# A change to a kernel

A Trainium2 kernel in raw Bass. Each change is traced through the code before it is run; then its result is given, and at the end why.

## The inputs

From the reference program:

~~~python
D_MODEL = 1024
BATCH = 1
SEQ = 512
DEPTH = 1
GRID_W = 64
CTX_LEN = 256
HG_HEADS = 4
HG_DK = 128
HG_DV = 128
HG_KEY = HG_HEADS * HG_DK
HG_VAL = HG_HEADS * HG_DV
HG_CHUNK = 64
ATT_HEADS = 8
ATT_KV_HEADS = 2
ATT_HEAD_DIM = 64
ATT_GROUPS = ATT_HEADS // ATT_KV_HEADS
ATT_Q = ATT_HEADS * ATT_HEAD_DIM
ATT_KV = ATT_KV_HEADS * ATT_HEAD_DIM
Q_BLOCK = 128
ROPE_AXIS_DIM = ATT_HEAD_DIM // 2
ROPE_THETA = 10000.0
N_EXPERTS = 16
EC_CAPACITY_FACTOR = 2
EXPERT_FF = 1024
IN_SPLITS = (HG_KEY, HG_KEY, HG_KEY, HG_VAL, HG_VAL, ATT_Q, ATT_KV, ATT_KV, D_MODEL, D_MODEL)
IN_COLS = 3 * HG_KEY + 2 * HG_VAL + ATT_Q + 2 * ATT_KV + 2 * D_MODEL
N_MOD = 6
NORM_EPS = 1e-6
HEAD_DIM = 64
N_ATTN_HEADS = 8
N_KV_GROUPS = 2
HEADS_PER_GROUP = N_ATTN_HEADS // N_KV_GROUPS
ATTN_WIDTH = N_ATTN_HEADS * HEAD_DIM
CONV_WIDTH = D_MODEL - ATTN_WIDTH
KV_WIDTH = N_KV_GROUPS * HEAD_DIM
N_BRANCH = 3
CMP_BLOCK = 32
CMP_STRIDE = 16
CMP_HIDDEN = 4 * HEAD_DIM
SEL_BLOCK = 64
WINDOW = 512
def setup_inputs(seed=0):
    out = dict(first_inputs(seed))
    for name, value in second_inputs(seed + 1).items():
        if name != "x":
            out[name + "_2"] = value
    return out
def setup_inputs(seed=0):
    import zlib
    import numpy as np
    out = dict(_drawn_inputs(seed))
    spreads = {}
    factors = {'ctx': 4.917,
     'b_mod': 3.23,
     'hg_norm_g': 3.653,
     'q_norm_g': 8.0,
     'k_norm_g': 8.0,
     'g_mix_norm_2': 3.026,
     'g_q_2': 8.0,
     'g_k_2': 8.0,
     'b_cmp1_2': 8.0,
     'b_cmp2_2': 30.916,
     'g_out_2': 4.507,
     'g_ffn_norm_2': 4.195}
    for name, (base, spread) in spreads.items():
        noise = np.random.default_rng([zlib.crc32(name.encode()), seed]).standard_normal(out[name].shape)
        drawn = base * np.exp(spread * noise) if base else spread * noise
        out[name] = __import__('jax').numpy.asarray(drawn.astype(out[name].dtype))
    for name, factor in factors.items():
        out[name] = (out[name] * factor).astype(out[name].dtype)
    return out
~~~

## The kernel

This version passes the check below. Parts that the changes do not touch are left out, as marked.

~~~python
import itertools
from contextlib import ExitStack
import numpy as np
import concourse.bass as bass
from concourse import mybir
F32 = mybir.dt.float32
F32R = mybir.dt.float32r
U8 = mybir.dt.uint8
U32 = mybir.dt.uint32
ALU = mybir.AluOpType
ACT = mybir.ActivationFunctionType
AX = mybir.AxisListType.X
NS = 8
# ... lines 14 to 23 left out
        self.sem, self.n, self.at, self.known, self.total = sem, 0, {}, False, 0
    def up(self, key=None):
        self.n += 1
        if key is not None:
            assert self.at.get(key, self.n) == self.n, key
            self.at[key] = self.n
        return 1
    def also(self, key):
        self.at[key] = self.n
# ... lines 33 to 47 left out
        self.nc, self.at, self.hi = nc, lo, hi
    def take(self, name, shape, dt=F32):
        words = -(-int(np.prod(shape[1:])) * mybir.dt.size(dt) // 4)
        words = -(-words // 8) * 8
        assert self.at + words <= self.hi, (name, self.at + words - self.hi)
        t = self.nc.alloc_sbuf_tensor_at(name, list(shape), dt, offset=BASE + 4 * self.at)
        self.at += words
        return t.ap()
class Ring:
    FIRST = (0, 6, 2, 0, 4, 3)
    ONCE = {7: "gathered", 15: "gathered", 19: "mixed"}
    def __init__(self, tensor, sems, units, more, once):
# ... lines 60 to 62 left out
        self.slots, self.value, self.before, self.free = [], [], [], {}
        at, n, turn, count = 0, 0, 0, [0] * len(self.places)
        holder = [None] * NS + [what for what, _ in more] + [self.ONCE[n] for n in self.ONCE]
        whole, cycle = self.number["gate"], []
        for i, (name, sources, k, width) in enumerate(units):
# ... lines 68 to 77 left out
            else:
                if cycle:
                    at, cycle = (at + turn % (NS + len(more))) % NS, []
                size, top = 1 if k * width <= 2048 else 2, 4 if i < whole else NS
                at = self.FIRST[i] if i < 6 else 0 if at + size > top or i in (6, whole) else at
# ... lines 83 to 85 left out
                at = (at + size) % NS if i > whole else at + size
# ... lines 87 to 97 left out
    def view(self, name):
        i = self.number[name]
        _, _, k, n = self.units[i]
# ... lines 101 to 159 left out
        for _ in range(more):
            next(filler, None)
def program(nc, d, out):
# ... lines 163 to 165 left out
    CONST, KEEP, HT, DYN, END = 16384, 18720, 28448, 34592, 53144
# ... lines 167 to 190 left out
    pT, st = m2.take("pT", [128, 6, 2, 2, 128]), m2.take("st", [128, 2, 6, 2, 2])
# ... lines 192 to 234 left out
    m7 = Area(nc, m6.at, END)
# ... lines 236 to 247 left out
    gat, q2 = m8.take("gat", [128, 4, 24]), m8.take("q2", [128, 4, 512])
# ... lines 249 to 253 left out
    m10 = Area(nc, HT, HT + 2056)
    kT2, slopes = m10.take("kT2", [128, 2, 512]), m10.take("slopes", [128, 8, 128], F32R)
    distR = Area(nc, HT + 4104, DYN).take("distR", [128, 512], F32R)
    m10 = Area(nc, DYN + 5216, END)
# ... lines 258 to 265 stand in the diff
    hdk, tA2 = m10.take("hdk", [128, 256]), m10.take("tA2", [128, 128])
    m11 = Area(nc, HT, END)
    hR3, wR3 = m11.take("hR3", [128, 2, 8, 512], F32R), m11.take("wR3", [128, 2, 2, 1024], F32R)
    xR3, tmp = m11.take("xR3", [128, 2, 8, 512], F32R), m11.take("tmp", [128, 4, 512])
# ... lines 270 to 288 left out
    class Banks:
        def __init__(self, lo, hi):
            self.lo, self.hi, self.at = lo, hi, lo
        def take(self, T, key, freed, n=1):
            b = self.lo if self.at + n > self.hi else self.at
            self.at = b + n if b + n < self.hi else self.lo
            for sem_, value in dict.fromkeys(emptied[i] for i in range(b, b + n) if emptied[i]):
                T.wait_ge(sem_, value)
            emptied[b:b + n] = [freed] * n
            where[key] = b, n
            return bank(key)
    def by_eight(row, q):
        return row.rearrange("t (k p) -> t k p", k=8)[:, :, 64 * q:64 * q + 64]
    def bank(key):
        b, n = where.get(key, (0, 2))
        return PS[:, 512 * b:512 * (b + n)]
# ... lines 305 to 312 left out
    W = Ring(ring, [sem(f"w_slot{i}") for i in range(NS + len(more) + len(once))], weight_units(d), more, once)
# ... lines 314 to 322 left out
    pe_mm, act_hi, dve_lo = signal("pe_mm"), signal("act_hi"), signal("dve_lo")
# ... lines 324 to 326 left out
    pe_sel, act_sel, dve_sel = signal("pe_sel"), signal("act_sel"), signal("dve_sel")
# ... lines 328 to 331 left out
    def col_chunks(name, unit, n_tiles, tiles_of_unit, nk=8):
# ... lines 333 to 362 left out
    def parts(wR, chunks, n):
        _, _, ks, cs, _ = chunks[n]
# ... lines 365 to 367 left out
        at = (n + (chunks is not mix_chunks)) % 2
# ... lines 369 to 374 left out
    def pe(T):
# ... lines 376 to 498 left out
        def attention(pool, last):
            T.wait_ge(*act_in["qT", 3])
            def scores(u):
# ... lines 502 to 504 left out
                for g in range(2):
                    gs = slice(64 * g, 64 * g + 64)
# ... lines 507 to 515 left out
            def values(n):
                b = last.take(T, ("v", n), act_att["o", n])
                T.wait_ge(*act_att["pT", n, 1])
                for c in range(6):
                    for g in range(2):
                        mm = T.matmul(b[64 * g:64 * g + 64, 0:256], avs[:, c, 64 * g:64 * g + 64],
                                      pT[:, c, g].rearrange("p j q -> p (j q)"), start=(c == 0), stop=(c == 5))
                mm.then_inc(pe_att.sem, pe_att.up(("v", n)))
# ... lines 524 to 852 left out
        def second():
            pool = Banks(0, 8)
            for n, (key, *_) in enumerate(sec_chunks):
# ... lines 856 to 872 left out
                else:
# ... lines 874 to 879 left out
                    for i in range(4):
                        for k in range(2):
                            for j, (s, t) in enumerate(TERMS):
# ... lines 883 to 888 left out
        def select():
            early, pool, four = Banks(0, 8), Banks(4, 8), Banks(0, 4)
            T.wait_ge(*dve_sec["qn", 1])
            for i in range(4):
                b = early.take(T, ("q2T", i), act_sel["q2T", i])
                for j in range(4):
                    mm = turn(b[:, 128 * j:128 * j + 128], q2[:, i, 128 * j:128 * j + 128])
                mm.then_inc(pe_sel.sem, pe_sel.up(("q2T", i)))
            for v, src in enumerate((ksw, kww)):
# ... lines 898 to 900 left out
                mm.then_inc(pe_sel.sem, pe_sel.up(("k2T", v)))
            b = early.take(T, "vc2", act_sel["rinv"])
            for k in range(4):
                T.wait_ge(*act_sel["vc2", k])
                T.matmul(b, ones, sq[:, k % 2, :], start=(k == 0), stop=(k == 3)) \
                    .then_inc(pe_sel.sem, pe_sel.up(("vc2", k)))
# ... lines 907 to 914 left out
            mm.then_inc(pe_sel.sem, pe_sel.up("hdk"))
            for v in range(2):
                W.free["cmp", v] = pe_sel["hdk"]
            T.wait_ge(*act_sel["k2T", 1])
# ... lines 919 to 934 stand in the diff
                T.wait_ge(*act_sel["hdk"])
                for hh in range(2):
                    mm = turn(b[:, 128 * hh:128 * hh + 128], hdk[:, 128 * hh:128 * hh + 128])
                mm.then_inc(pe_sel.sem, pe_sel.up("hdn"))
            def compress2():
                T.wait_ge(*act_sel["hdn"])
                for v in range(2):
# ... lines 942 to 946 left out
                    mm.then_inc(pe_sel.sem, pe_sel.up(("kc", v)))
            def compress3():
                b = pool.take(T, "kcT", act_sel["kcT"])
                T.wait_ge(*dve_sel["kcn"])
                turn(b[:, 0:32], kcm[:, 0, :], 32).then_inc(pe_sel.sem, pe_sel.up("kcT"))
            def c_scores(i):
                T.wait_ge(*act_sel["kcT"])
                b = pool.take(T, ("cs", i), dve_sel["cs", i], 2)
                for j in range(4):
                    for g in range(2):
                        gs = slice(64 * g, 64 * g + 64)
                        mm = T.matmul(b[:, 512 * g + 32 * j:512 * g + 32 * j + 32], q2T[gs, j, 128 * i:128 * i + 128],
                                      kcT[gs, :], start=True, stop=True)
                mm.then_inc(pe_sel.sem, pe_sel.up(("cs", i)))
            def c_turn(i):
                b = pool.take(T, ("cpT", i), dve_sel["cpT", i], 2)
                T.wait_ge(*dve_sel["cp", i])
                for h in range(8):
# ... lines 965 to 975 stand in the diff
                i = sel_steps[m][0]
                b = pool.take(T, ("o2", i), dve_sel["mx", i])
                T.wait_ge(*dve_sel["cpT", i])
                for g in range(2):
                    gs = slice(64 * g, 64 * g + 64)
                    T.matmul(b[gs, :], kcm[:, 1, gs], cpT[:, 4 * g:4 * g + 4, :].rearrange("p j q -> p (j q)"),
                             start=True, stop=False)
                for v, vt in enumerate((ksw, kww)):
                    T.wait_ge(*act_sel["pT", m - 1 + v, 1 - v])
                    if v:
                        T.wait_ge(*dve_sel["pT", m, 1])
                    for c in range(i + 1):
                        for g in range(2):
                            mm = T.matmul(b[64 * g:64 * g + 64, :], vt[:, c, 128 + 64 * g:192 + 64 * g],
                                          pT2[v][:, c, g].rearrange("p j q -> p (j q)"), start=False,
                                          stop=(v == 1 and c == i))
                mm.then_inc(pe_sel.sem, pe_sel.up(("o", i)))
            def square2(i):
# ... lines 994 to 997 left out
                mm.then_inc(pe_sel.sem, pe_sel.up(("tot", i)))
# ... lines 999 to 1002 left out
        def ffn():
# ... lines 1004 to 1006 left out
            for n, (key, *_) in enumerate(ffn_chunks):
# ... lines 1008 to 1060 left out
        first, gates, levels, rest = Banks(0, 4), Banks(0, 2), Banks(2, 4), Banks(4, 8)
# ... lines 1062 to 1070 left out
        for _ in zero:
            pass
        both = attention(rest, levels)
        for q in range(3):
            weave([combine(levels, q), prepare(gates, q + 1), modulation(gates, *MODS[q])] +
                  ([head_norms()] if q == 2 else []), both, FILL[q])
        for _ in both:
            pass
        ahead = gate_tiles(rest)
        weave([combine(levels, 3), modulation(gates, *MODS[3])], ahead, (2,))
        for _ in ahead:
# ... lines 1082 to 1092 left out
    def attention_order(scores, scale, turn_p, values):
        for n in range(18):
            if n < 16:
                scores(2 * n)
            if n % 2 and n > 1:
                values(n - 2)
# ... lines 1099 to 1102 left out
                turn_p(n - 1, 0)
            yield
            if 1 <= n < 17:
                turn_p(n - 1, 1)
# ... lines 1107 to 1130 stand in the diff
        for i, (t, name, k) in enumerate(((0, "c", 8), (0, "c_ctx", 8), (0, "norm1_g", 8), (0, "norm2_g", 8),
                                          (0, "final_norm_g", 8), (0, "g_mix_norm_2", 8), (0, "g_out_2", 8),
                                          (0, "g_ffn_norm_2", 8), (0, "b_mod", 48), (0, "hg_norm_g", 4),
                                          (1, "hg_lb_logits", 16), (1, "conv_w_2", 12), (1, "b_cmp1_2", 4),
                                          (1, "pe_cmp_2", 32))):
            src = d[name].rearrange("(r p) -> r p", p=128)
            if first <= i < first + n and name == "g_out_2":
                E.dma_start(rows[at[t]:at[t] + 4, t, :].rearrange("j (g e) -> j g e", g=2),
                            d[name][0:512].rearrange("(g j e) -> j g e", g=2, e=64)).then_inc(done, 16)
                E.dma_start(rows[at[t] + 4:at[t] + 8, t, :], src[4:8]).then_inc(done, 16)
            elif first <= i < first + n:
                E.dma_start(rows[at[t]:at[t] + k, t, :], src).then_inc(done, 16)
            at[t] += k
    def act(A):
        def copy_hi(wR, chunks, n):
            key, unit, ks, cs, _ = chunks[n]
# ... lines 1147 to 1149 left out
            A.copy(parts(wR, chunks, n)[0], W.view(unit)[:, ks, cs]).then_inc(act_hi.sem, act_hi.up(key))
        def inverse_root(to, src, scale, s, key, bias=None):
            A.activation(to, src, ACT.Ln, bias=eps if bias is None else bias, scale=scale).then_inc(s.sem, s.up())
            A.wait_ge(*s.last)
            A.activation(to, to, ACT.Exp, scale=-0.5).then_inc(s.sem, s.up(key))
        def setup():
# ... lines 1156 to 1158 left out
            def squares(tiles, arrived):
                A.wait_ge(arrived, 16)
                for i in tiles:
                    if s.n:
                        A.wait_ge(*s.last)
                    A.activation(sqj, xt[:, i, :], ACT.Square, accum_out=ss[:, i:i + 1]).then_inc(s.sem, s.up(("ss", i)))
# ... lines 1165 to 1167 left out
            def tokens(k):
# ... lines 1169 to 1172 left out
                A.copy(hSt[:, k - 1, :], hT[:, k - 1, 256:768]).then_inc(s.sem, s.up(("hi", k - 1)))
                A.wait_ge(*act_in["hx", k])
                A.copy(hSt[:, k, :], hT[:, k, 256:768]).then_inc(s.sem, s.up(("hi", k)))
# ... lines 1176 to 1189 left out
            A.activation(lbt[:, 1:3, :], lbt[:, 1:3, :], ACT.Exp).then_inc(s.sem, s.up("lb"))
# ... lines 1191 to 1201 left out
        def qkv():
# ... lines 1203 to 1207 left out
            for i in range(4):
                A.wait_ge(*pe_in["aq", i])
                A.copy(aq[:, i, :], bank(("aq", i))).then_inc(s.sem, s.up(("aq", i)))
# ... lines 1211 to 1213 left out
            for i in range(6):
                A.wait_ge(*pe_in["akv", i])
                A.copy(akv[:, i, :], bank(("akv", i))[:, 0:128]).then_inc(s.sem, s.up(("ak", i)))
                A.copy(avs[:, i, :], bank(("akv", i))[:, 128:256]).then_inc(s.sem, s.up(("av", i)))
            copy_hi(wS, first_chunks, 7)
            root("k", 12)
        def turn_keys():
            for i in range(6):
                A.wait_ge(*pe_in["kT", i])
                A.copy(kT[:, 128 * i:128 * i + 128], bank(("kT", i))[:, 0:128]).then_inc(act_in.sem, act_in.up(("kT", i)))
# ... lines 1224 to 1227 left out
        def attention():
            s = act_att
            def scores(u):
# ... lines 1231 to 1234 left out
                for g in range(2):
                    c = A.activation(pb[n % 2][:, g, 384 * kh:384 * kh + 384], bank(("s", u))[:, 512 * g:512 * g + 384], ACT.Exp,
                                     bias=st[:, n % 2, 0, kh, g:g + 1], accum_out=st[:, n % 2, 1, kh, g:g + 1])
                c.then_inc(s.sem, s.up(("e", u)))
            def scale(n):
                A.wait_ge(*dve_att["gap", n])
                A.activation(st[:, n % 2, 3], st[:, n % 2, 3], ACT.Exp).then_inc(s.sem, s.up(("gap", n)))
            def turn_p(n, g):
# ... lines 1243 to 1245 left out
                A.copy(pT[:, :, g, n % 2, :], bank(("t", n, g))[:, 0:768].rearrange("p (c q) -> p c q", q=128)) \
                    .then_inc(s.sem, s.up(("pT", n, g)))
            def values(n):
                i, j = divmod(n, 4)
                A.wait_ge(*pe_att["v", n])
                A.copy(oattT[:, j - 1:j + 1, 128 * i:128 * i + 128],
                       bank(("v", n))[:, 0:256].rearrange("p (j q) -> p j q", j=2)).then_inc(s.sem, s.up(("o", n)))
            yield from attention_order(scores, scale, turn_p, values)
        def mod_rows(j):
            A.wait_ge(*pe_mod["product", j])
            A.wait_ge(*pe_mod["turned", j - 1])
            A.copy(mrow, bank(("mod", j))).then_inc(act_mod.sem, act_mod.up(("row", j)))
        def modulation(wait, js):
# ... lines 1259 to 1265 left out
        def prepare(q):
# ... lines 1267 to 1269 left out
            def gates(h):
# ... lines 1271 to 1276 left out
                for to, sc in ((LF, 1.0), (KK, -1.0)):
                    A.activation(to[:, h, 256:768], b[:, 0:512], ACT.Sigmoid, scale=sc).then_inc(s.sem, s.up())
                    c = A.activation(to[:, h, 0:256], b[:, 512:768], ACT.Sigmoid, scale=sc)
                    c.then_inc(s.sem, s.up(("f", q, h) if to is KK else None))
                if q == 0:
                    copy_hi(wS, first_chunks, 8 + h)
            def query(h):
                if r == 0:
                    A.wait_ge(*pe_scan["q", q, h])
                    A.copy(qhs[hp][:, h, :], bank(("q", q, h))).then_inc(s.sem, s.up(("q", q, h)))
# ... lines 1287 to 1315 left out
            if r == 0:
                A.wait_ge(*dve_scan["l6", q])
                A.activation(LF, LF, ACT.Exp).then_inc(s.sem, s.up(("lf", q)))
# ... lines 1319 to 1362 left out
        def mix():
# ... lines 1364 to 1380 left out
            def after(key):
                if key[0] == "mg":
                    branch_gate(*key[1:])
                elif key[0] == "wb":
                    br, t = key[1:]
                    if br and t >= 5:
                        A.wait_ge(*pe_mm[("mg", 1, 7), 0])
                        for k in (range(5), (5,), (6, 7))[t - 5]:
                            A.wait_ge(*dve_mix["u", 8 + k])
                            A.copy(hR1(0, k), uT[:, k, :]).then_inc(s.sem, s.up(("uR", k)))
                    if br and 1 <= t < 5:
                        for k in (2 * t - 2, 2 * t - 1):
                            A.wait_ge(*pe_mix["xT", k])
                            A.copy(xT[:, k, :], bank(("xT", k))).then_inc(s.sem, s.up(("xT", k)))
# ... lines 1395 to 1397 left out
                    if br == 0 and t == 7:
# ... lines 1399 to 1402 left out
                        for k in range(4):
                            A.copy(aR[0][:, k], oattT[:, k, :]).then_inc(s.sem, s.up(("a2", k)))
# ... lines 1405 to 1441 left out
        def router():
# ... lines 1443 to 1449 left out
            A.activation(lgt, lgt, ACT.Exp).then_inc(s.sem, s.up("lg"))
# ... lines 1451 to 1459 left out
            A.copy(gr, gv[:, ::-1]).then_inc(s.sem, s.up("gr"))
# ... lines 1461 to 1498 left out
        def second():
            s = act_sec
            def after(key):
# ... lines 1502 to 1506 left out
                if key[0] in ("kv", "q", "kw") and key[1] == 6:
# ... lines 1508 to 1520 left out
                    for i in range(4):
# ... lines 1522 to 1525 left out
                        elif key[0] == "q":
                            c = A.activation(q2[:, i, :].rearrange("p (j g e) -> p g j e", g=2, e=64),
                                             b[:, 0:512].rearrange("p (g j e) -> p g j e", g=2, e=64), ACT.Copy, scale=sc)
                        else:
                            A.activation(kww[:, i, :], b[:, 0:256], ACT.Copy, scale=sc).then_inc(s.sem, s.up())
                            c = A.activation(gat[:, i, :], b[:, 256:280], ACT.Sigmoid, scale=sc)
                        c.then_inc(s.sem, s.up((key[0], i)))
            A.wait_ge(*pe_moe["sums", 1])
            for n in range(1, len(sec_chunks) + 1):
                if n < len(sec_chunks):
                    copy_hi(wR2, sec_chunks, n)
                if n == 2:
                    A.wait_ge(*dve_sec["rm"])
                    A.activation(rinv, bank(("sum2", 0))[:, 0:512], ACT.Ln, bias=eps, scale=1.0 / (32 * 1024)) \
# ... lines 1540 to 1543 left out
                    A.activation(cN, cN, ACT.Exp, scale=-0.5).then_inc(s.sem, s.up("cN"))
                    A.activation(rinv, rinv, ACT.Exp, scale=-0.5).then_inc(s.sem, s.up("rinv"))
                after(sec_chunks[n - 1][0])
        def select():
# ... lines 1548 to 1550 left out
            for i in range(4):
                A.wait_ge(*pe_sel["q2T", i])
                A.copy(q2T[:, :, 128 * i:128 * i + 128], bank(("q2T", i)).rearrange("p (j q) -> p j q", j=4)) \
                    .then_inc(s.sem, s.up(("q2T", i)))
            for v in range(2):
                A.wait_ge(*pe_sel["k2T", v])
                A.copy(kT2[:, v, :], bank(("k2T", v))).then_inc(s.sem, s.up(("k2T", v)))
            for k in range(4):
                if k >= 2:
                    A.wait_ge(*pe_sel["vc2", k - 2])
                A.activation(sq[:, k % 2, :], vc[:, k, :], ACT.Square).then_inc(s.sem, s.up(("vc2", k)))
            A.wait_ge(s_k2, 64)
            A.copy(distR, dist).then_inc(s.sem, s.up("dist"))
            A.wait_ge(*pe_sel["vc2", 3])
            inverse_root(rinv, bank("vc2")[:, 0:512], 1.0 / 512, s, "rinv")
# ... lines 1566 to 1578 stand in the diff
                for hh in range(2):
                    for v in range(2):
                        o = 128 * hh + 64 * v
                        c = A.activation(hdn[:, hh, 64 * v:64 * v + 64], bank("hdn")[:, o:o + 64], ACT.Gelu_apprx_tanh,
                                         bias=colB[:, 28 + 2 * v + hh:29 + 2 * v + hh])
# ... lines 1584 to 1587 left out
            def compress3():
                A.wait_ge(*pe_sel["kcT"])
                A.copy(kcT, bank("kcT")[:, 0:32]).then_inc(s.sem, s.up("kcT"))
            def c_exp(i):
# ... lines 1592 to 1605 stand in the diff
                if i < 2:
                    A.wait_ge(*pe_sel["tot", i + 2])
                A.activation(sq[:, i % 2, :], bank(("o2", i)), ACT.Square).then_inc(s.sem, s.up(("sqa", i)))
            def square2(i):
                if i == 0:
                    A.wait_ge(*pe_sel["tot", 0])
# ... lines 1612 to 1622 stand in the diff
                    A.wait_ge(*dve_sel["tot", 1])
                    A.activation(rinv[:, 128:512], rinv[:, 128:512], ACT.Ln).then_inc(s.sem, s.up())
                    A.wait_ge(*s.last)
                    A.activation(rinv[:, 128:512], rinv[:, 128:512], ACT.Exp, scale=-0.5).then_inc(s.sem, s.up("rinv1"))
            def conv_hi(ks):
                for k in ks:
                    A.copy(hR3[:, 0, k - 4], mixT[:, k, :]).then_inc(act_ffn.sem, act_ffn.up(("mR", k)))
            select_order(scores, compress1, compress2, compress3, lambda i: None, c_exp, lambda i: None, lambda i: None,
                         lambda i: None, drain, turn2, values2, square2)
        def ffn():
            s = act_ffn
            for n in range(len(ffn_chunks) + 1):
                if 0 < n < len(ffn_chunks):
                    copy_hi(wR3, ffn_chunks, n)
                if n == 0:
                    A.wait_ge(*dve_sel["n2"])
                    for k in range(4):
                        A.copy(hR3[:, 0, k + 4], mixT[:, k, :]).then_inc(s.sem, s.up(("mR", k)))
                    continue
                key = ffn_chunks[n - 1][0]
                if key[0] == "wo2":
# ... lines 1644 to 1650 left out
                    if t == 7:
                        A.wait_ge(*dve_ffn["mR", 7])
                        for i in range(4):
                            for q in range(2):
# ... lines 1655 to 1658 left out
                                A.copy(xo[:, i, q, :], bank(("xo", i, q))).then_inc(s.sem, s.up(("xo", i, q)))
                elif key[0] == "up":
# ... lines 1661 to 1666 left out
                    A.copy(uR[:, r % 2, 0, j], tmp[:, j, :]).then_inc(s.sem, s.up(("uR", r, j)))
        setup()
        qkv()
        def head_norms():
            for h in range(2):
# ... lines 1672 to 1676 left out
                A.activation(dg, dg, ACT.Exp, scale=-0.5).then_inc(act_scan.sem, act_scan.up(("hn", h)))
# ... lines 1678 to 1681 left out
        def tokens(ks):
            for k in ks:
                A.copy(hR1(0, k), hT[:, k, 256:768]).then_inc(act_mix.sem, act_mix.up(("hR", k)))
# ... lines 1685 to 1719 left out
        for _ in zero:
# ... lines 1721 to 1725 left out
        for _ in both:
# ... lines 1727 to 1735 left out
    def dve(V):
# ... lines 1737 to 1761 left out
        def setup():
# ... lines 1763 to 1785 left out
            def scale(a, z):
                V.wait_ge(*act_in["rms", a])
                V.reciprocal(ss[:, a:z], ss[:, a:z]).then_inc(s.sem, s.up())
                V.wait_ge(*s.last)
                for i in range(a, z):
                    V.tensor_scalar(xt[:, i, :], xt[:, i, :], ss[:, i:i + 1], None, ALU.mult) \
                        .then_inc(s.sem, s.up(("xn", i)))
# ... lines 1793 to 1842 left out
        def head_norm(s, src, nt, nh, gain, scale, t, r, name, act, P=128):
# ... lines 1844 to 1924 left out
            def scale(n):
                neg, total, low, gap, part, r = (st[:, n % 2, x] for x in range(6))
                V.wait_ge(*dve_att["max", 2 * n + 1])
                V.tensor_tensor(low[:, 0, :], neg[:, 0, :], neg[:, 1, :], ALU.min).then_inc(s.sem, s.up())
                V.wait_ge(*s.last)
                V.tensor_tensor(gap, low[:, 0:1, :].broadcast_to([128, 2, 2]), neg, ALU.subtract) \
                    .then_inc(s.sem, s.up(("gap", n)))
                V.wait_ge(*act_att["gap", n])
                V.tensor_tensor(part, gap, total, ALU.mult).then_inc(s.sem, s.up())
                V.wait_ge(*s.last)
                V.tensor_tensor(low[:, 1, :], part[:, 0, :], part[:, 1, :], ALU.add).then_inc(s.sem, s.up())
                V.wait_ge(*s.last)
                V.reciprocal(low[:, 1, :], low[:, 1, :]).then_inc(s.sem, s.up())
                V.wait_ge(*s.last)
                V.tensor_tensor(r, gap, low[:, 1:2, :].broadcast_to([128, 2, 2]), ALU.mult).then_inc(s.sem, s.up())
                V.wait_ge(*s.last)
                for g in range(2):
                    for kh in range(2):
                        p = pb[n % 2][:, g, 384 * kh:384 * kh + 384]
                        V.tensor_scalar(p, p, r[:, kh, g:g + 1], None, ALU.mult).then_inc(s.sem, s.up())
                s.also(("sc", n))
# ... lines 1946 to 2004 left out
        def combine(q):
# ... lines 2006 to 2034 left out
            def scale(l):
                def view(a):
                    return a.rearrange("p h (b u m) -> p h b u m", u=2, m=LEVELS[l])
                xv, kv, qv, yv = (view(a) for a in (Xs[l % 2], KK[:, :, 256:768], qh, Ys[l % 2]))
                a, b = (kv, qv) if r == 0 else (qv, kv)
                V.wait_ge(*act_scan["x", q, l])
                if l >= 2:
                    V.wait_ge(*pe_scan["lv", q, l - 2])
                V.tensor_tensor(yv[:, :, :, 0, :], xv[:, :, :, 0, :], a[:, :, :, 0, :], ALU.mult).then_inc(s.sem, s.up())
                V.tensor_tensor(yv[:, :, :, 1, :], xv[:, :, :, 1, :], b[:, :, :, 1, :], ALU.mult) \
                    .then_inc(s.sem, s.up(("y", q, l)))
            def level(l):
                m = LEVELS[l]
                to = SS.rearrange("p c h (b u m) -> p (c h) b u m", u=2, m=m)[:, :, :, 1 - r, :]
# ... lines 2049 to 2186 left out
        def router():
# ... lines 2188 to 2199 left out
            V.tensor_tensor(lgt, lgt, rinvc.unsqueeze(2).broadcast_to([128, 4, 16]), ALU.mult).then_inc(s.sem, s.up())
            V.wait_ge(*s.last)
            V.tensor_tensor(lgt, lgt, crow.unsqueeze(1).broadcast_to([128, 4, 16]), ALU.add).then_inc(s.sem, s.up())
            V.wait_ge(*s.last)
            V.tensor_reduce(lst[:, 0, :], lgt, AX, ALU.max).then_inc(s.sem, s.up())
# ... lines 2205 to 2208 left out
            V.tensor_reduce(lst[:, 1, :], lgt, AX, ALU.add).then_inc(s.sem, s.up())
            V.wait_ge(*s.last)
            V.reciprocal(lst[:, 2, :], lst[:, 1, :]).then_inc(s.sem, s.up())
# ... lines 2212 to 2352 left out
        def select():
# ... lines 2354 to 2357 left out
            for v in range(2):
                for g in range(2):
                    source = shA[:, 2 * v + g, :].rearrange("p (i l) -> p i l", l=16)
                    for half in range(2):
                        src = source[:, half:half + 31, :].rearrange("p i (l u) -> p l u i", u=2)[:, :, 0, :]
                        pe_ = colB[:, 32 + 16 * v + 8 * half:40 + 16 * v + 8 * half]
                        V.tensor_tensor(blkT[:, 8 * half:8 * half + 8, v, g, 0:31], src,
                                        pe_.unsqueeze(2).broadcast_to([128, 8, 31]), ALU.add).then_inc(s.sem, s.up())
# ... lines 2366 to 2390 stand in the diff
                    V.wait_ge(*pe_sel["kc", v])
                    V.tensor_tensor(kcm[:, v, :].rearrange("p (g e) -> p g e", g=2),
                                    bank(("kc", v))[0:32, 0:128].rearrange("p (g e) -> p g e", g=2),
                                    gb[0:32, 6 + v, :].unsqueeze(1).broadcast_to([32, 2, 64]), ALU.add) \
# ... lines 2395 to 2405 left out
            def c_scores(i):
                V.wait_ge(*pe_sel["cs", i])
                if i < 3:
                    V.wait_ge(*pe_sel["cpT", i + 1])
                V.tensor_tensor(cp.rearrange("p (g j) s -> p g j s", g=2),
# ... lines 2411 to 2413 left out
                V.tensor_reduce(cst[:, 0, :], cp[:, :, 0:31], AX, ALU.max).then_inc(s.sem, s.up())
                V.wait_ge(*s.last)
                V.tensor_tensor(cp, cp, cst[:, 0, :].unsqueeze(2).broadcast_to([128, 8, 32]), ALU.subtract) \
                    .then_inc(s.sem, s.up(("cd", i)))
            def c_norm(i):
                V.wait_ge(*act_sel["ce", i])
                V.tensor_tensor(cp, cp, cmk[:, i, :].unsqueeze(1).broadcast_to([128, 8, 32]), ALU.mult) \
                    .then_inc(s.sem, s.up())
                V.wait_ge(*s.last)
                V.tensor_reduce(cst[:, 1, :], cp[:, :, 0:31], AX, ALU.add).then_inc(s.sem, s.up())
                V.wait_ge(*s.last)
                V.tensor_scalar(cst[:, 1, :], cst[:, 1, :], 1e-30, None, ALU.max).then_inc(s.sem, s.up())
                V.wait_ge(*s.last)
                V.reciprocal(cst[:, 1, :], cst[:, 1, :]).then_inc(s.sem, s.up())
                V.wait_ge(*s.last)
                V.tensor_tensor(cst[:, 2, :], cst[:, 1, :], gat[:, i, 0:24:3], ALU.mult).then_inc(s.sem, s.up())
                V.wait_ge(*s.last)
                V.tensor_tensor(cp, cp, cst[:, 2, :].unsqueeze(2).broadcast_to([128, 8, 32]), ALU.mult) \
                    .then_inc(s.sem, s.up(("cp", i)))
            def c_put(i):
                V.wait_ge(*pe_sel["cpT", i])
                if i < 3:
                    V.wait_ge(*pe_sel["o", i + 1])
# ... lines 2437 to 2452 stand in the diff
                    V.wait_ge(*act_sel["rinv1"])
                    V.tensor_tensor(mixT[:, 0:4, 128:512], mixT[:, 0:4, 128:512],
                                    rinv[:, 128:512].unsqueeze(1).broadcast_to([128, 4, 384]), ALU.mult).then_inc(s.sem, s.up())
                V.wait_ge(*act_sel["sqa", i])
                V.tensor_tensor(mixT[:, 0:4, 128 * i:128 * i + 128],
                                bank(("o2", i))[:, 0:512].rearrange("p (k q) -> p k q", k=4),
                                colA[:, 48:52].unsqueeze(2).broadcast_to([128, 4, 128]), ALU.mult) \
                    .then_inc(s.sem, s.up(("mx", i)))
            def square2(i):
                if i:
                    V.wait_ge(*pe_sel["tot", i])
                    V.tensor_scalar(rinv[:, 128 * i:128 * i + 128], bank(("tot2", i))[:, 0:128], 1.0 / 512, EPS, ALU.mult,
                                    ALU.add).then_inc(s.sem, s.up(("tot", i)))
                else:
                    V.wait_ge(*act_sel["rms2", 0])
                    V.reciprocal(rinv[:, 0:128], rinv[:, 0:128]).then_inc(s.sem, s.up())
                    V.wait_ge(*s.last)
                    V.tensor_tensor(mixT[:, 0:4, 0:128], mixT[:, 0:4, 0:128],
# ... lines 2471 to 2479 stand in the diff
            mix_conv()
            select_order(scores, lambda: None, compress2, lambda: None, c_scores, lambda i: None, c_norm, lambda i: None,
                         c_put, drain, turn2, values2, square2)
# ... lines 2483 to 2576 left out
        for _ in zero:
# ... lines 2578 to 2582 left out
        for _ in both:
# ... lines 2584 to 2592 left out
    def pool(G):
# ... lines 2594 to 2640 left out
        for h in range(8):
            G.tensor_scalar(slopes[:, h, :], ident, float(np.float32(2.0 ** -(h + 1))), None, ALU.mult) \
                .then_inc(pool_sec.sem, pool_sec.up())
        pool_sec.also("slopes")
# ... lines 2645 to 2649 left out
    def sync(S):
        S.dma_start(ident, d["k_ident"]).then_inc(s_ident, 16)
        S.dma_start(xt[:, 2:6, :], d["x"].rearrange("(t p) n -> p t n", p=128)).then_inc(s_x, 16)
        for i in W.order():
            name, sources, _, _ = W.units[i]
# ... lines 2655 to 2660 left out
            for ps, ks, src in sources:
                S.dma_start(W.view(name)[ps, ks, :], src).then_inc(W.ready(name)[0], 16)
        for b in range(8):
            i, q = b // 2, b % 2
# ... lines 2665 to 2671 stand in the diff
    for g in signals.values():
        g.known, g.total, g.n = True, g.n, 0
    emptied[:] = [None] * 8
    pe(nc.tensor)
# ... lines 2676 to 2680 left out
def constants():
# ... lines 2682 to 2685 left out
    for i, h in enumerate(LEVELS):
# ... lines 2687 to 2733 left out
~~~

## The check

Each version is built for the chip and then run in the instruction-level simulator with its race detector on. The run must end, and the outputs must be finite and agree with the reference within bounds. A version can fail by a data race, a semaphore race, a deadlock, NaN or inf, wrong values, a read of memory that it has not written, or a refusal by the build. The simulator fills memory that was never written with NaN and refuses most reads of bytes that still belong to an earlier tile.

## Change 1, to the kernel above

~~~diff
--- before.py
+++ after.py
@@ -258,8 +258,8 @@
     q2T, p2b = m10.take("q2T", [128, 4, 512]), m10.take("p2b", [128, 2, 2, 512])
     pT2 = [m10.take(f"pT2{v}", [128, 4, 2, 4, 128]) for v in range(2)]
     kcm, kcT = m10.take("kcm", [32, 2, 128]), m10.take("kcT", [128, 32])
-    cp, st2, cst = m10.take("cp", [128, 8, 32]), m10.take("st2", [128, 4, 3, 2]), m10.take("cst", [128, 3, 8])
-    p2 = [q2[:, 0:2, :], q2[:, 2:4, :], p2b[:, 0], p2b[:, 1]]
+    cp, st2, cst = m10.take("cp", [128, 8, 32]), m10.take("st2", [128, 4, 3, 8]), m10.take("cst", [128, 3, 8])
+    p2 = [p2b[:, 0], p2b[:, 1], q2[:, 0:2, :], q2[:, 2:4, :]]
     cpT = Area(nc, DYN, DYN + 1024).take("cpT", [32, 8, 128])
     m10 = Area(nc, DYN + 9312, END)
     blkT, hdn = m10.take("blkT", [128, 16, 2, 2, 32]), m10.take("hdn", [128, 2, 256])
@@ -919,16 +919,18 @@
             T.wait_ge(*act_sel["dist"])
             T.wait_ge(*pool_sec["slopes"])
             def scores(m):
-                i, j, v = sel_steps[m]
+                i, js, v = sel_steps[m]
                 nk = 128 * (i + 1)
                 b = four.take(T, ("s2", m), act_sel["e", m], 2)
-                for g in range(2):
-                    gs = slice(64 * g, 64 * g + 64)
-                    T.matmul(b[:, 512 * g:512 * g + nk], q2T[gs, j, 128 * i:128 * i + 128], kT2[gs, v, 0:nk],
-                             start=True, stop=False)
-                for g in range(2):
-                    mm = T.matmul(b[:, 512 * g:512 * g + nk], slopes[:, 4 * g + j, :], distR[:, 512 - nk:512],
-                                  start=False, stop=True)
+                for j in js:
+                    at = nk * (j - js[0])
+                    for g in range(2):
+                        gs = slice(64 * g, 64 * g + 64)
+                        T.matmul(b[:, 512 * g + at:512 * g + at + nk], q2T[gs, j, 128 * i:128 * i + 128], kT2[gs, v, 0:nk],
+                                 start=True, stop=False)
+                    for g in range(2):
+                        mm = T.matmul(b[:, 512 * g + at:512 * g + at + nk], slopes[:, 4 * g + j, :], distR[:, 512 - nk:512],
+                                      start=False, stop=True)
                 mm.then_inc(pe_sel.sem, pe_sel.up(("s", m)))
             def compress1():
                 b = pool.take(T, "hdn", act_sel["hdn"])
@@ -965,11 +967,11 @@
                     mm = turn(b[0:32, 128 * h:128 * h + 128], cp[:, h, :])
                 mm.then_inc(pe_sel.sem, pe_sel.up(("cpT", i)))
             def turn2(m):
-                i, j, v = sel_steps[m]
+                i, js, v = sel_steps[m]
                 T.wait_ge(*dve_sel["sc", m])
                 for g in range(2):
                     b = pool.take(T, ("pT2", m, g), (dve_sel if v * g else act_sel)["pT", m, g])
-                    for c in range(i + 1):
+                    for c in range(len(js) * (i + 1)):
                         mm = turn(b[:, 128 * c:128 * c + 128], p2[m % 4][:, g, 128 * c:128 * c + 128])
                     mm.then_inc(pe_sel.sem, pe_sel.up(("pT", m, g)))
             def values2(m):
@@ -1107,24 +1109,35 @@
             if n < 16:
                 scale(n)
             yield
+    def turned2(m, g):
+        i, js, v = sel_steps[m]
+        to, b = pT2[v][:, 0:i + 1, g, js[0]:js[-1] + 1, :], bank(("pT2", m, g))[:, 0:128 * len(js) * (i + 1)]
+        if len(js) == 1:
+            return to[:, :, 0, :], b.rearrange("p (c q) -> p c q", q=128)
+        if i == 0:
+            return to[:, 0], b.rearrange("p (j q) -> p j q", q=128)
+        return to.rearrange("p c j q -> p j c q"), b.rearrange("p (j c q) -> p j c q", c=i + 1, q=128)
     def select_order(scores, compress1, compress2, compress3, c_scores, c_exp, c_norm, c_turn, c_put, drain, turn2, values2,
                      square2):
-        for m in range(36):
-            if m < 32:
+        pieces = {3: (3, 4, 5, 7, 8), 2: (9, 10, 11, 13, 14), 1: (16, 17, 18, 19, 20), 0: (21, 21, 22, 22, 23)}
+        n_steps = len(sel_steps)
+        ends = list(last_of.values())
+        for m in range(n_steps + 4):
+            if m < n_steps:
                 scores(m)
             if m < 3:
                 (compress1, compress2, compress3)[m]()
-            if m >= 3 and (m - 3) % 8 == 7:
+            if m - 3 in ends:
                 values2(m - 3)
-            if 2 <= m < 34:
+            if 2 <= m < n_steps + 2:
                 turn2(m - 2)
             for n, step in enumerate((c_scores, c_exp, c_norm, c_turn, c_put)):
-                at = (3, 4, 5, 7, 8)[n], (9, 10, 11, 13, 14)[n]
-                if m == at[0] or m >= at[1] and (m - at[1]) % 8 == 0 and m < 32:
-                    step(3 if m == at[0] else 3 - m // 8)
-            if m in (32, 33):
-                drain(m)
-            if m >= 4 and (m - 4) % 8 == 7:
+                for i in range(3, -1, -1):
+                    if pieces[i][n] == m:
+                        step(i)
+            if m in (n_steps, n_steps + 1):
+                drain(m - n_steps)
+            if m - 4 in ends:
                 square2(sel_steps[m - 4][0])
     def load_rows(E, first, n, done):
         at = [0, 0]
@@ -1566,13 +1579,17 @@
             A.wait_ge(*pe_sel["hdk"])
             A.copy(hdk, bank("hdk")[:, 0:256]).then_inc(s.sem, s.up("hdk"))
             def scores(m):
-                nk = 128 * (sel_steps[m][0] + 1)
+                i, js, _ = sel_steps[m]
+                nk = 128 * (i + 1)
                 if m >= 4:
                     A.wait_ge(*pe_sel["pT", m - 4, 1])
                 A.wait_ge(*dve_sel["max", m])
                 for g in range(2):
-                    c = A.activation(p2[m % 4][:, g, 0:nk], bank(("s2", m))[:, 512 * g:512 * g + nk], ACT.Exp,
-                                     bias=st2[:, m % 4, 0, g:g + 1], accum_out=st2[:, m % 4, 1, g:g + 1])
+                    for j in range(len(js)):
+                        x = len(js) * g + j
+                        c = A.activation(p2[m % 4][:, g, nk * j:nk * j + nk],
+                                         bank(("s2", m))[:, 512 * g + nk * j:512 * g + nk * j + nk], ACT.Exp,
+                                         bias=st2[:, m % 4, 0, x:x + 1], accum_out=st2[:, m % 4, 1, x:x + 1])
                 c.then_inc(s.sem, s.up(("e", m)))
             def compress1():
                 A.wait_ge(*pe_sel["hdn"])
@@ -1592,14 +1609,12 @@
                 A.wait_ge(*dve_sel["cd", i])
                 A.activation(cp[:, :, 0:31], cp[:, :, 0:31], ACT.Exp).then_inc(s.sem, s.up(("ce", i)))
             def turn2(m):
-                i, j, v = sel_steps[m]
-                if i < 3 and j + v == 0:
+                i, js, v = sel_steps[m]
+                if i < 3 and js[0] + v == 0:
                     A.wait_ge(*pe_sel["o", i + 1])
                 for g in range(2 - v):
                     A.wait_ge(*pe_sel["pT", m, g])
-                    A.copy(pT2[v][:, 0:i + 1, g, j, :],
-                           bank(("pT2", m, g))[:, 0:128 * i + 128].rearrange("p (c q) -> p c q", q=128)) \
-                        .then_inc(s.sem, s.up(("pT", m, g)))
+                    A.copy(*turned2(m, g)).then_inc(s.sem, s.up(("pT", m, g)))
             def values2(m):
                 i = sel_steps[m][0]
                 A.wait_ge(*pe_sel["o", i])
@@ -1612,11 +1627,11 @@
                     A.activation(rinv[:, 0:128], bank(("tot2", 0))[:, 0:128], ACT.Sqrt, bias=eps, scale=1.0 / 512) \
                         .then_inc(s.sem, s.up(("rms2", 0)))
             def drain(m):
-                if m == 32:
-                    A.wait_ge(*pe_sel["s", 31])
+                if m == 0:
+                    A.wait_ge(*pe_sel["s", len(sel_steps) - 1])
                     A.wait_ge(*dve_sel["conv"])
                     conv_hi((4, 5))
-                    A.wait_ge(*pe_sel["pT", 29, 1])
+                    A.wait_ge(*pe_sel["pT", len(sel_steps) - 3, 1])
                     copy_hi(wR3, ffn_chunks, 0)
                 else:
                     conv_hi((6, 7))
@@ -2366,25 +2381,32 @@
             V.memset(blkT[:, :, :, :, 31:32], 0.0).then_inc(s.sem, s.up("blk"))
             V.wait_ge(s_k2, 64)
             def scores(m):
-                nk = 128 * (sel_steps[m][0] + 1)
+                i, js, _ = sel_steps[m]
+                nk, nj = 128 * (i + 1), len(js)
+                b = bank(("s2", m))
+                b = b.rearrange("p (g x) -> p g x", g=2)[:, :, 0:nk] if nj == 1 else b.rearrange("p (x k) -> p x k", k=nk)
                 V.wait_ge(*pe_sel["s", m])
-                V.tensor_reduce(st2[:, m % 4, 0, :], bank(("s2", m)).rearrange("p (g x) -> p g x", g=2)[:, :, 0:nk], AX,
-                                ALU.max, negate=True).then_inc(s.sem, s.up(("max", m)))
+                V.tensor_reduce(st2[:, m % 4, 0, 0:2 * nj], b, AX, ALU.max, negate=True).then_inc(s.sem, s.up(("max", m)))
                 if m:
                     scale(m - 1)
             def scale(m):
-                i, j, v = sel_steps[m]
-                nk = 128 * (i + 1)
-                r = st2[:, m % 4, 2, :]
+                i, js, v = sel_steps[m]
+                nk, nj = 128 * (i + 1), len(js)
+                r = st2[:, m % 4, 2, 0:2 * nj]
+                gates = gat[:, i, :].rearrange("p (g j b) -> p g j b", g=2, b=3)[:, :, js[0]:js[-1] + 1, 1 + v]
                 V.wait_ge(*act_sel["e", m])
-                V.reciprocal(r, st2[:, m % 4, 1, :]).then_inc(s.sem, s.up())
+                V.reciprocal(r, st2[:, m % 4, 1, 0:2 * nj]).then_inc(s.sem, s.up())
                 V.wait_ge(*s.last)
-                V.tensor_tensor(r, r, gat[:, i, :].rearrange("p (g j b) -> p g j b", g=2, b=3)[:, :, j, 1 + v], ALU.mult) \
+                V.tensor_tensor(r.rearrange("p (g j) -> p g j", g=2), r.rearrange("p (g j) -> p g j", g=2), gates, ALU.mult) \
                     .then_inc(s.sem, s.up())
                 V.wait_ge(*s.last)
-                for g in range(2):
-                    p = p2[m % 4][:, g, 0:nk]
-                    V.tensor_scalar(p, p, r[:, g:g + 1], None, ALU.mult).then_inc(s.sem, s.up())
+                if nj == 1:
+                    for g in range(2):
+                        p = p2[m % 4][:, g, 0:nk]
+                        V.tensor_scalar(p, p, r[:, g:g + 1], None, ALU.mult).then_inc(s.sem, s.up())
+                else:
+                    p = p2[m % 4].rearrange("p g (j k) -> p (g j) k", k=nk)
+                    V.tensor_tensor(p, p, r.unsqueeze(2).broadcast_to([128, 2 * nj, nk]), ALU.mult).then_inc(s.sem, s.up())
                 s.also(("sc", m))
             def compress2():
                 for v in range(2):
@@ -2437,16 +2459,14 @@
                 V.tensor_copy(cpT, bank(("cpT", i))[0:32, :].rearrange("p (h q) -> p h q", h=8)) \
                     .then_inc(s.sem, s.up(("cpT", i)))
             def turn2(m):
-                i, j, v = sel_steps[m]
-                if m == 30:
-                    scale(31)
+                i, js, v = sel_steps[m]
+                if m == len(sel_steps) - 2:
+                    scale(m + 1)
                 if v:
-                    if i < 3 and j == 0:
+                    if i < 3 and js[0] == 0:
                         V.wait_ge(*pe_sel["o", i + 1])
                     V.wait_ge(*pe_sel["pT", m, 1])
-                    V.tensor_copy(pT2[1][:, 0:i + 1, 1, j, :],
-                                  bank(("pT2", m, 1))[:, 0:128 * i + 128].rearrange("p (c q) -> p c q", q=128)) \
-                        .then_inc(s.sem, s.up(("pT", m, 1)))
+                    V.tensor_copy(*turned2(m, 1)).then_inc(s.sem, s.up(("pT", m, 1)))
             def values2(m):
                 i = sel_steps[m][0]
                 if i == 0:
@@ -2471,9 +2491,9 @@
                                     rinv[:, 0:128].unsqueeze(1).broadcast_to([128, 4, 128]), ALU.mult) \
                         .then_inc(s.sem, s.up("n2"))
             def drain(m):
-                if m == 33:
+                if m == 1:
                     sub_lo(wR3, ffn_chunks, 0)
-                for k in (4, 5) if m == 32 else (6, 7):
+                for k in (4, 5) if m == 0 else (6, 7):
                     V.wait_ge(*act_ffn["mR", k])
                     V.tensor_tensor(hR3[:, 1, k - 4], mixT[:, k, :], hR3[:, 0, k - 4].bitcast(F32), ALU.subtract) \
                         .then_inc(dve_ffn.sem, dve_ffn.up(("mR", k)))
@@ -2665,7 +2685,9 @@
             S.wait_ge(*dve_ffn["xo", 7, b])
             S.dma_start(out[128 * i:128 * i + 128, 512 * q:512 * q + 512], xo[:, i, q, :]).then_inc(s_out, 16)
         S.wait_ge(s_out, 16 * 8)
-    sel_steps = [(i, j, v) for i in range(3, -1, -1) for j in range(4) for v in range(2)]
+    sel_steps = [(i, js, v) for i, together in ((3, 1), (2, 1), (1, 2), (0, 4))
+                 for js in (range(j, j + together) for j in range(0, 4, together)) for v in range(2)]
+    last_of = {step[0]: m for m, step in enumerate(sel_steps)}
     quiet = Silent()
     for write in (pe, act, dve, pool, sync):
         write(quiet)
~~~

### Trace

**Step 1. The hunks.**
- Allocation: `st2` grows from 24 to 96 words per partition. The order of `p2` is swapped, so `p2b` is slots 0 and 1 and `q2` is slots 2 and 3.
- PE `scores`: several j share a pair of banks.
- PE `turn2`: turns `len(js)*(i+1)` blocks.
- `turned2` is new, and `select_order` has new positions.
- - ACT `scores` and `turn2` take several j; its `drain` is renumbered.
- - DVE `scores`, `scale` and `turn2` take several j too; its `drain` is renumbered.
- `sel_steps` holds ranges, and `last_of` is new.

**Step 2. Steps and schedule.** i=3 gives m 0..7, i=2 gives 8..15, i=1 gives 16..19 with two j each, and i=0 gives 20 and 21 with four j. So n=22 and the ends are 7, 15, 19, 21. `values2` runs in iterations 10, 18, 22, 24 and `square2` in 11, 19, 23, 25. `turn2` runs in 2..23 and `drain` in 22 and 23. The pieces of i=1 fall at 16, 17, 18, 19, 20, those of i=0 at 21, 21, 22, 22, 23. `sel_steps` and `last_of` are assigned before `write(quiet)`, so each name exists when used.

**Step 3. Space.** From DYN+5216: q2T 2048, p2b 2048, pT2 8192, kcm 256, kcT 32, cp 256, st2 96, cst 24. The end is DYN+18168, and END is DYN+18552. That leaves 384 words, or 1536 bytes. `cst` moves up 72 words; no printed tensor lies there.

**Step 4. Score banks.** For i=1, nk=256: j at 0 and 256, g at 0 and 512. For i=0, nk=128: at is 0, 128, 256, 384. No matmul crosses a bank. Does the second j's `start=True` harm the first j? The loop finishes both g with `stop=True` for one j before starting the next. The Trainium skill's PSUM page says the start clears bits over the bank and not data, and nothing accumulates onto the first j again. The sums stay.

**Step 5. Maximum and exp.** DVE views 1024 columns as `"p (x k)"`: x is 4 or 8, equal to nj*g+j. ACT uses `x = len(js) * g + j` for bias and accumulator. The output `st2[..., 0:2*nj]` is at most 8 wide, which the new shape holds. The increment on the last activation covers the earlier ones, as ScalarE is strict FIFO.

**Step 6. Scale.** `gates` is [128, 2, nj] and r as `(g j)` matches it. `p2[m % 4].rearrange("p g (j k) -> p (g j) k")` needs g stride 512 = nj*nk: 2*256 and 4*128 both hold, and both `p2b[:, 0]` and `q2[:, 0:2, :]` have g stride 512. `r` is waited for with `s.last`. The multiply has both inputs in SBUF on partition 0 onward, so it is legal.

**Step 7. Transposed layout.** p2 holds column nk*j+128*c, so PE turns blocks j-major. `turned2` reads `(j c q)` with c=2 for i=1 and writes `"p c j q -> p j c q"`. For i=0 it uses `to[:, 0]` with j and q. For one j it gives the old form. `values2` reads c, g, (j q), which agrees. The operands have at most three free dims.

**Step 8. Ring of p2.** ACT at m waits for `pT, m-4, 1`. For m=0, p2b is now written two iterations sooner. ACT waits for `max, 0`, which follows PE's `s, 0` and all earlier DVE work, `mix_conv` included. Slots 2 and 3 overwrite q2 only after the q2T transposes, which PE issued earlier. That closes on `A.wait_ge(*dve_sel["max", m])`.

**Step 9. The drain.** wR3 covers DYN+2048..6144, and q2T starts at DYN+5216. The drain waits for `pT, 19, 1`, while steps 20 and 21 still run. Their slots are 0 and 1, p2b at DYN+7264..9312, outside wR3. Slots 2 and 3 finish with 18 and 19; the swap therefore fits 22 steps. Does `c_scores(0)`, now in iteration 21 after `turn2(19)`, still read q2T? ACT's own `c_exp(0)` waits for `cd, 0`, which follows `cs, 0`, before the drain. `conv_hi((4, 5))` overwrites kT2 only after `s, 21`.

**Step 10. `c_norm(0)` beside the drain.** It now runs on DVE in iteration 22, unordered with ACT's drain copies. It reads cp and cst, outside those ranges, and gat and cmk. Could the copies hit gat? Before the change, `scale(31)` read gat equally unordered with the drain, so a hit would have been a race there too. The place of cmk is left out; this stays the one open point.

**Step 11. Waits across iterations.** `values2(19)` on PE in 22 needs pT 18 and 19 (done by 21) and cpT 1 (put in 20). ACT `turn2(20)` waits for `o, 1`, which PE issues earlier in 22. `c_put(0)` in 23 waits for `o, 1` too. `values2(21)` in 24 needs cpT 0 (23) and pT 21 (23). On DVE, `rinv1` needs `tot, 1` from 23, before 24. ACT's sq reuse waits for tot 3 and tot 2, issued in 11 and 19.

**Step 12. Pool banks 4..7.** In iteration 22, `c_turn(0)` takes two banks, and then in 23 `turn2(21)` takes two. A hit on cpT's banks would deadlock, since DVE `turn2(21)` precedes `c_put(0)`. From each start (4, 5 or 6), the next two single takes land on the other two banks: 4,5 then 6,7; 5,6 then 7,4; 6,7 then 4,5. No hit.
Iteration 19 differs: `c_turn(1)`, then `square2(2)` takes one, then `turn2(18)` takes two, and `pT, 18, 1` reuses a cpT(1) bank. PE waits for `c_put(1)`. On DVE in iteration 20 that follows `scores(20)`, whose PE scores were issued before, and `turn2(18)`, which does nothing as v=0. So it proceeds.
In 23, `square2(1)` may wait for `c_put(0)`, whose own waits are `cpT, 0` and `o, 1`, both issued in 22.

**Step 13. cp and mixT.** `c_scores(0)` in 21 waits for `cpT, 1` from 19. `mx, 1` from 22 is complete before the multiply in 24, since `c_norm(0)` waits for later counts of the same semaphore.

**Step 14. Weighing.** No fault was found. The riskiest new access is the early drain copy into wR3 beside steps 20 and 21, closed by `A.wait_ge(*pe_sel["pT", len(sel_steps) - 3, 1])` together with the swapped `p2`. What remains is the unseen place of cmk and of the tail region where cst moved; a race there would be the failure. The forecast is a pass.

Verdict before the run: it passes the check (chance of passing: 84 in 100).

### Result

The version passed the check. It also gave the right result on a Trainium2 chip.

## Why change 1 passed

A near version failed with a data race:

~~~text
RaceCondition: Single-core race (core 0)
READ(q2_153) without proper synchronization with prior op WRITE(wR3_179) which is Activation instruction #745, but this READ is only synchronized with Activation instructions through #740.
Prior Instruction I-9665 : ACT TensorCopy wait:S[w_slot4]>=304 out=[dt.float32r@wR3_179_set+2048:[[4096, 128], [1, 1024]]] in=[dt.float32@ring_49_set+8192:[[16384, 128], [512, 8], [1, 128]]]  update:S[act_hi]++1
[cut]
~~~

From that version to this one:

~~~diff
--- before.py
+++ after.py
@@ -260,5 +260,5 @@
     kcm, kcT = m10.take("kcm", [32, 2, 128]), m10.take("kcT", [128, 32])
     cp, st2, cst = m10.take("cp", [128, 8, 32]), m10.take("st2", [128, 4, 3, 8]), m10.take("cst", [128, 3, 8])
-    p2 = [q2[:, 0:2, :], q2[:, 2:4, :], p2b[:, 0], p2b[:, 1]]
+    p2 = [p2b[:, 0], p2b[:, 1], q2[:, 0:2, :], q2[:, 2:4, :]]
     cpT = Area(nc, DYN, DYN + 1024).take("cpT", [32, 8, 128])
     m10 = Area(nc, DYN + 9312, END)
~~~

The drain is the weak place. ACT runs `copy_hi(wR3, ffn_chunks, 0)` after `A.wait_ge(*pe_sel["pT", len(sel_steps) - 3, 1])`, which is step 19 of steps 0 to 21. Steps 20 and 21 use slots `m % 4` = 0 and 1. ACT's own `turn2(20)`, earlier in iteration 22, has already waited for both transposes of step 20; step 21 may still be scaled and transposed, in slot 1.

With `p2 = [p2b[:, 0], p2b[:, 1], q2[:, 0:2, :], q2[:, 2:4, :]]` those slots are `p2b`, DYN+7264 to DYN+9312. `wR3` ends at DYN+6144. The `q2` slots serve steps 18 and 19, whose transposes the wait covers.

The near version differs only in that list: its slots 0 and 1 were `q2`. Its message names an ACT write of `wR3_179` and a read of `q2_153` ordered only through ACT #740, while the write is #745. The message does not name the reader; likely it is the scaling or a transpose of step 21. The place of `q2` is left out; the message shows that it shares bytes with `wR3`.

The rule comes from the code and the message: the wait on step n-3 covers the slots of steps 18 and 19, ACT's `turn2(20)` covers step 20, and nothing before the copy covers step 21, so the slot of step 21 must live outside the reused bytes.

The trace in hindsight. The forecast was right. Step 9 decided it: the drain waits for step 19, steps 20 and 21 use slots 0 and 1, and `p2b` lies outside `wR3`. It never placed `q2`, whose address is left out, so "the swap therefore fits 22 steps" was inferred; the near run confirms it. Step 8 also rests on left-out lines for what used the bytes of `p2b` earlier. Step 10 left `cmk` open and excused `gat` by the earlier kernel; the pass settles both for the simulator's race detector, and the space left for `cst` in step 3 as well. The recounted sums, banks and iterations agree. One statement is false: step 9 says that steps 20 and 21 still run at the drain, and step 14 repeats it. ACT's `turn2(20)` waits for `pT, 20, 0` and `pT, 20, 1` before `drain(0)`, so only step 21 can still be reading its slot. The forecast does not change.

To carry over. When a change alters the number of steps in a rotating buffer whose slots lie in different regions, recompute which slots the last steps use and compare them with the bytes that the first writer after the loop reuses under its wait.
